# A change to a kernel

A Trainium2 kernel in Tile. Each change is traced through the code before it is run; then its result is given, and at the end why.

## The inputs

From the reference program:

~~~python
D_MODEL = 1024
BATCH = 1
SEQ = 512
DEPTH = 2
CTX_LEN = 256
GRID_W = 64
EPS = 1e-6
N_MOD = 6
N_HEADS = 8
N_KV_HEADS = 2
GQA_GROUP = N_HEADS // N_KV_HEADS
HEAD_DIM = 64
WINDOW = 128
ATTN_BLOCK = 128
ATTN_W = N_HEADS * HEAD_DIM
KV_W = N_KV_HEADS * HEAD_DIM
ROPE_BASE = 10000.0
ROPE_FREQS = HEAD_DIM // 4
POOL_SIZES = (2, 4, 8, 16)
POOL_GROUP_W = 64
POOL_W = len(POOL_SIZES) * POOL_GROUP_W
SGU_CHUNK = 128
SGU_GROUPS = 4
SGU_W = 256
SGU_GROUP_W = SGU_W // SGU_GROUPS
N_BRANCH = 3
Q_OFF = 0
K_OFF = Q_OFF + ATTN_W
V_OFF = K_OFF + KV_W
POOL_OFF = V_OFF + KV_W
SGU_U_OFF = POOL_OFF + POOL_W
SGU_V_OFF = SGU_U_OFF + SGU_W
GATE_OFF = SGU_V_OFF + SGU_W
IN_W = GATE_OFF + N_BRANCH * D_MODEL
PEER_HEADS = 8
PEER_KEYS = 128
PEER_EXPERTS = PEER_KEYS * PEER_KEYS
PEER_KEY_DIM = 256
PEER_HALF = PEER_KEY_DIM // 2
PEER_TOPK = 16
PEER_BLOCK = 128
kernel_name = "hybrid_dit_window_attn_pool_sgu_peer"
_drawn_inputs = setup_inputs
def setup_inputs(seed: int = 0) -> dict:
    key = jax.random.key(seed)
    ks = jax.random.split(key, 24)
    nrm = jax.random.normal
    f32 = jnp.float32
    L, D = DEPTH, D_MODEL
    return {
        "x": nrm(ks[0], (BATCH, SEQ, D), f32),
        "c": nrm(ks[1], (BATCH, D), f32),
        "ctx": nrm(ks[2], (BATCH, CTX_LEN, D), f32),
        "c_ctx": nrm(ks[3], (D,), f32),
        "w_mod": nrm(ks[4], (L, D, N_MOD * D), f32) * (0.5 * D ** -0.5),
        "b_mod": 0.02 * nrm(ks[5], (L, N_MOD * D), f32),
        "g_mix": 1.0 + 0.02 * nrm(ks[6], (L, D), f32),
        "g_ffn": 1.0 + 0.02 * nrm(ks[7], (L, D), f32),
        "w_in": nrm(ks[8], (L, D, IN_W), f32) * D ** -0.5,
        "attn_sink": 0.5 * nrm(ks[9], (L, N_HEADS), f32),
        "pool_w": nrm(ks[10], (L, len(POOL_SIZES), POOL_GROUP_W, POOL_GROUP_W), f32) * POOL_GROUP_W ** -0.5,
        "pool_scale": 1.0 + 0.02 * nrm(ks[11], (L, POOL_W), f32),
        "sgu_w": nrm(ks[12], (L, SGU_GROUPS, SGU_CHUNK, SGU_CHUNK), f32) * SGU_CHUNK ** -0.5,
        "sgu_b": 1.0 + 0.02 * nrm(ks[13], (L, SGU_GROUPS, SGU_CHUNK), f32),
        "w_br_attn": nrm(ks[14], (L, ATTN_W, D), f32) * ATTN_W ** -0.5,
        "w_br_pool": nrm(ks[15], (L, POOL_W, D), f32) * POOL_W ** -0.5,
        "w_br_sgu": nrm(ks[16], (L, SGU_W, D), f32) * SGU_W ** -0.5,
        "w_out": nrm(ks[17], (L, D, D), f32) * D ** -0.5,
        "peer_wq": nrm(ks[18], (L, D, PEER_HEADS * PEER_KEY_DIM), f32) * D ** -0.5,
        "peer_subkeys": nrm(ks[19], (L, PEER_HEADS, 2, PEER_KEYS, PEER_HALF), f32) * PEER_HALF ** -0.5,
        "peer_u": nrm(ks[20], (L, PEER_EXPERTS, D), f32) * D ** -0.5,
        "peer_v": 0.5 * nrm(ks[21], (L, PEER_EXPERTS, D), f32),
        "g_final": 1.0 + 0.02 * nrm(ks[22], (D,), f32),
    }
def setup_inputs(seed=0):
    import zlib
    import numpy as np
    out = dict(_drawn_inputs(seed))
    spreads = {}
    factors = {'g_mix': 4.432,
     'g_ffn': 25.352,
     'attn_sink': 8.0,
     'pool_scale': 5.971,
     'sgu_b': 19.228,
     'g_final': 8.028}
    for name, (base, spread) in spreads.items():
        noise = np.random.default_rng([zlib.crc32(name.encode()), seed]).standard_normal(out[name].shape)
        drawn = base * np.exp(spread * noise) if base else spread * noise
        out[name] = jnp.asarray(drawn.astype(out[name].dtype))
    for name, factor in factors.items():
        out[name] = (out[name] * factor).astype(out[name].dtype)
    return out
~~~

## The kernel

This version passes the check below. Parts that the changes do not touch are left out, as marked.

~~~python
from contextlib import ExitStack
import numpy as np
import concourse.bass as bass
import concourse.tile as tile
from concourse import mybir
from concourse._compat import with_exitstack
F32 = mybir.dt.float32
F32R = mybir.dt.float32r
F16 = mybir.dt.float16
I32 = mybir.dt.int32
U32 = mybir.dt.uint32
AF = mybir.ActivationFunctionType
ALU = mybir.AluOpType
AX = mybir.AxisListType
PSUM = bass.MemoryType.PSUM
DRAM = bass.MemoryType.DRAM
P = 128
D = 1024
NCH = D // P
SEQ = 512
CTX = 256
DEPTH = 2
EPS = 1e-6
NEG = -1e30
FLOW = -3.0e38
NM = 48
NEXP = P * P
SHUF = [(i + 16) % 32 for i in range(32)]
SLOTS = 128
NCAND = 136
GT = 32
GI = 4
GATHERED = (0, 128)
BRANCHES = ((2, "wbrS", 2), (1, "wbrP", 2), (0, "wbrA", 4))
RESIDENT = (40, 48)
RAW = ((3, 3), (3, 3))
class Background:
    def __init__(self):
        self.jobs = []
        self.busy = False
        self.in_order = True
    def add(self, gen, rate):
        job = [gen, rate, 0.0]
        self.jobs.append(job)
        return job
    def step(self, job):
        self.busy = True
        if next(job[0], self) is self:
            self.jobs.remove(job)
        self.busy = False
    def tick(self):
        if self.busy:
            return
        for job in list(self.jobs):
            job[2] += job[1]
            while job[2] >= 1.0 and job in self.jobs:
                job[2] -= 1.0
                self.step(job)
    def drain(self, job):
        while job in self.jobs:
            self.step(job)
@with_exitstack
def tile_backbone(ctx: ExitStack, tc: tile.TileContext, A, out, dbg=None):
    nc = tc.nc
    pe, dve, act, pool, sp = nc.tensor, nc.vector, nc.scalar, nc.gpsimd, nc.sync
    cp = ctx.enter_context(tc.tile_pool(name="const", bufs=1))
    dr = ctx.enter_context(tc.tile_pool(name="scratch", bufs=1, space=DRAM))
    bg = Background()
    A["vf"] = A["v"].rearrange("l i j d -> (l i j) d")
    def const(name, shape, dt, src):
        t = cp.tile(shape, dt, name=name)
        sp.dma_start(t, src)
        return t
    ident = const("ident", [P, P], F32, A["k_ident"])
    identR = cp.tile([P, P], F32R, name="identR")
    dve.tensor_copy(identR, ident)
    mask = cp.tile([P, 384], F32R, name="mask")
    with tc.tile_pool(name="tmp", bufs=1) as tmp:
        mask32 = tmp.tile([P, 384], F32, name="mask32")
        sp.dma_start(mask32, A["k_mask"])
        dve.tensor_copy(mask, mask32)
    io2 = cp.tile([P, P, 2], F16, name="io2")
    pool.iota(io2, pattern=[[1, P], [0, 2]], base=0, channel_multiplier=0, allow_small_or_imprecise_dtypes=True)
    io8 = cp.tile([P, 16, 8], F16, name="io8")
    pool.iota(io8, pattern=[[1, 16], [0, 8]], base=0, channel_multiplier=0, allow_small_or_imprecise_dtypes=True)
    ones = cp.tile([P, 1], F32, name="ones")
    dve.memset(ones, 1.0)
    onesR = cp.tile([P, P], F32R, name="onesR")
    dve.tensor_copy(onesR, ones.to_broadcast([P, P]))
    xT = cp.tile([P, NCH, SEQ], F32, name="xT")
    kcz = cp.tile([P, 2, 2, CTX], F32R, name="kcz")
    dve.memset(kcz.rearrange("p a b t -> p (a b t)").bitcast(F32), 0.0)
    vc = cp.tile([P, 2, P], F32, name="vc")
    gains = const("gains", [P, 5, NCH], F32, A["gains"])
    mod = [cp.tile([P, 2, NM], F32, name=f"mod{l}") for l in range(DEPTH)]
    bm = const("bm", [P, DEPTH, NM], F32, A["bmod"])
    cD = dr.tile([P, NCH, CTX], F32, name="cD")
    ctx_right = ExitStack()
    def load_silu(pl):
        silu = pl.tile([P, 2, D], F32, name="silu", tag="silu", bufs=1)
        sp.dma_start(silu, bass.AP(tensor=A["cond"].tensor, offset=A["cond"].offset, ap=[[0, P], [1, 2 * D]]))
        act.activation(silu, silu, AF.Silu)
        return silu
    cols_in_order = [False]
    def mod_cols(pl, tag, bufs, silu, l, o, conds):
        w = pl.tile([P, D], F32, name="wm", tag=tag, bufs=bufs)
        sp.dma_start(w, A["wmodT"][l, o])
        for cd in conds:
            j = w if cd == conds[-1] else pl.tile([P, D], F32, name="mj", tag="mj", bufs=1)
            ins = dve.tensor_tensor_reduce(out=j, in0=w, in1=silu[:, cd], op0=ALU.mult, op1=ALU.add, scale=1.0,
                                           scalar=bm[:, l, o:o + 1], accum_out=mod[l][:, cd, o:o + 1])
            if l > 0 and bg.busy and cols_in_order[0]:
                tc.keep_in_program_order(ins)
            yield
    def mod_finish(l, cd, part):
        m = mod[l][:, cd]
        if part == 1:
            dve.scalar_tensor_tensor(m[:, 8:16], m[:, 8:16], 1.0, gains[:, l], op0=ALU.add, op1=ALU.mult)
        else:
            dve.tensor_scalar(m[:, 16:24], m[:, 16:24], 0.5, None, op0=ALU.mult)
            dve.scalar_tensor_tensor(m[:, 32:40], m[:, 32:40], 1.0, gains[:, 2 + l], op0=ALU.add, op1=ALU.mult)
    def mods_pe(pl, ps, l, conds):
        for g in range(4):
            o = 8 + 2 * g
            w = pl.tile([P, NCH, 256], F32, name="wmn", tag="wmn", bufs=2)
            sp.dma_start(w, A["wmodN"][g])
            p = ps.tile([P, 256], F32, name="pmod", tag="mm")
            for c in range(NCH):
                pe.matmul(p[:2], conds[:, c], w[:, c], start=c == 0, stop=c == NCH - 1)
            r = pl.tile([2, 256], F32, name="rmod", tag="rmod", bufs=2)
            act.copy(r, p[:2])
            t = ps.tile([P, 2, 2], F32, name="tmod", tag="po", bufs=1)
            for k in range(2):
                pe.transpose(t[:, k], r[:, k * P:(k + 1) * P], ident[:2, :2])
            dve.tensor_tensor(mod[l][:, :, o:o + 2], t.rearrange("p k c -> p c k"),
                              bm[:, l:l + 1, o:o + 2].to_broadcast([P, 2, 2]), op=ALU.add)
            yield
    def mods(pl, tag, bufs, silu, l, cols, conds):
        for o in cols:
            yield from mod_cols(pl, tag, bufs, silu, l, o, conds)
        for cd in conds:
            mod_finish(l, cd, 1 if cols[0] < 16 else 2)
    turn = [0.0, 0.5]
    rawp = [None, 0, 0]
    def raw_pool(es, bufs, parts=2):
        rawp[:] = [es.enter_context(tc.tile_pool(name="wr", bufs=1)), bufs, parts]
    def sub_engine():
        turn[0] += turn[1]
        if turn[0] >= 1.0:
            turn[0] -= 1.0
            return dve
        return pool
    def load_split(src, n, own):
        raw = rawp[0].tile([P, n], F32, name="wraw", tag="wraw", bufs=rawp[1])
        sp.dma_start(raw, src)
        hp_, bufs = (own, 1) if own else (rawp[0], rawp[2])
        hi = hp_.tile([P, n], F32R, name="whi", tag="whi", bufs=bufs)
        lo = hp_.tile([P, n], F32R, name="wlo", tag="wlo", bufs=bufs)
        act.copy(hi, raw)
        sub_engine().tensor_tensor(lo, raw, hi.bitcast(F32), op=ALU.subtract)
        return hi, lo
    class Weights:
        def __init__(self, srcs, ahead=1, own=None):
            self.srcs = list(srcs)
            self.own = own
            self.ahead = ahead
            self.ready = [load_split(*self.srcs.pop(0), own) for _ in range(ahead)]
        def take(self):
            while self.srcs and len(self.ready) <= self.ahead:
                self.ready.append(load_split(*self.srcs.pop(0), self.own))
            got = self.ready.pop(0)
            bg.tick()
            return got
    def split(hi, lo, src):
        act.copy(hi, src)
        dve.tensor_tensor(lo, src, hi.bitcast(F32), op=ALU.subtract)
    def mm3(ps, wh, wl, xh, xl):
        n = len(wh)
        for i in range(n):
            pe.matmul(ps, wh[i], xh[i], start=i == 0, stop=False)
            pe.matmul(ps, wh[i], xl[i], start=False, stop=False)
        for i in range(n):
            pe.matmul(ps, wl[i], xh[i], start=False, stop=i == n - 1)
    def chunks(t, n=NCH, w=P):
        return [t[:, i * w:(i + 1) * w] for i in range(n)]
    def rsqrt(r, v, wk, n):
        y = wk.tile([P, n], F32, name="nr", tag="nr", bufs=2)
        t = wk.tile([P, n], F32, name="nt", tag="nt", bufs=2)
        dve.tensor_scalar(t.bitcast(I32), v.bitcast(I32), 1, None, op0=ALU.arith_shift_right)
        dve.tensor_scalar(y.bitcast(I32), t.bitcast(I32), -1.0, float(0x5F3759DF), op0=ALU.mult, op1=ALU.add)
        for i in range(3):
            dve.scalar_tensor_tensor(t, y, -0.5, y, op0=ALU.mult, op1=ALU.mult)
            dve.tensor_tensor(t, t, v, op=ALU.mult)
            dve.scalar_tensor_tensor(r if i == 2 else y, t, 1.5, y, op0=ALU.add, op1=ALU.mult)
    class Norm:
        def __init__(self, name, T, v, wk, tags, bufs):
            self.nb = T // P
            self.T, self.v, self.wk, self.tags, self.bufs = T, v[:, :self.nb], wk, tags, bufs
            self.r = cp.tile([P, self.nb], F32, name=f"rms{name}")
            self.n = 0
            self.sums = []
        def add(self, x):
            i = self.n % 4
            q = self.wk.tile([P, self.T], F32, name="nsq", tag=self.tags[i > 0], bufs=self.bufs[i > 0])
            act.activation(q, x, AF.Square)
            if i == 0:
                self.sums.append(q)
            elif self.n < NCH - 1:
                (dve if self.n > 3 else pool).tensor_tensor(self.sums[-1], self.sums[-1], q, op=ALU.add)
            else:
                self.sums.append(q)
            self.n += 1
            if self.n == NCH - 1:
                dve.tensor_tensor(self.sums[1], self.sums[1], self.sums[0], op=ALU.add)
            if self.n == NCH:
                for i in (1, 2):
                    for b in range(self.nb):
                        pe.matmul(self.v[:, b:b + 1], self.sums[i][:, b * P:(b + 1) * P], ones, start=i == 1 and b == 0,
                                  stop=i == 2 and b == self.nb - 1)
                dve.tensor_scalar(self.r, self.v, 1.0 / D, EPS, op0=ALU.mult, op1=ALU.add)
                rsqrt(self.r, self.r, self.wk, self.nb)
    def norm(name, x, T, wk, ps, tags, bufs):
        n = Norm(name, T, ps.tile([P, 512], F32, name="nv", tag="mm"), wk, tags, bufs)
        for c in x:
            n.add(c)
        return n.r
    def rstd_bc(r, T, wk, ps, nt):
        nb = T // P
        rh = wk.tile([P, nb], F32R, name="nrh", tag="nrh", bufs=1)
        rl = wk.tile([P, nb], F32, name="nrl", tag="nrl", bufs=1)
        dve.tensor_copy(rh, r)
        dve.tensor_tensor(rl, r, rh.bitcast(F32), op=ALU.subtract)
        dh, dl = (wk.tile([P, nb, P], F32R, name="ndg", tag="at", bufs=nt) for _ in range(2))
# ... lines 234 to 236 left out
        bc = ps.tile([P, T], F32, name="nbc", tag="mm")
        pe.matmul(bc, onesR, dh.rearrange("p b t -> p (b t)"), start=True, stop=False)
        pe.matmul(bc, onesR, dl.rearrange("p b t -> p (b t)"), start=False, stop=True)
        return bc
    def modulate(x, T, r, m, base, hp, wk, ps, nt, into=None):
        bc = rstd_bc(r, T, wk, ps, nt)
        h = None
        if into is None:
            h = hp.tile([P, 2, NCH, T], F32R, name="h", tag="h", bufs=1)
            into = parts(h)
        for c in range(NCH):
            t = wk.tile([P, T], F32, name="nx", tag="at", bufs=nt)
            dve.scalar_tensor_tensor(t, x[c], m[:, base + 8 + c:base + 9 + c], bc, op0=ALU.mult, op1=ALU.mult)
            sh = m[:, base + c:base + c + 1]
            if c % 4 == 1:
                act.activation(t, t, AF.Identity, bias=sh)
                act.copy(into[0][c], t)
                pool.tensor_tensor(into[1][c], t, into[0][c].bitcast(F32), op=ALU.subtract)
            else:
                act.activation(into[0][c], t, AF.Identity, bias=sh)
                dve.scalar_tensor_tensor(into[1][c], t, sh, into[0][c].bitcast(F32), op0=ALU.add, op1=ALU.subtract)
        return h
    def parts(h):
        return [h[:, 0, c] for c in range(NCH)], [h[:, 1, c] for c in range(NCH)]
    def proj(ps, ws, hh, hl, T):
        wh, wl = ws.take()
        p = ps.tile([P, T], F32, name="pj", tag="mm")
        mm3(p, chunks(wh), chunks(wl), hh, hl)
        return p
    def zero_padded(kz, src):
        for k in range(2):
            r = slice(64 * k, 64 * k + 64)
            split(kz[r, k, 0], kz[r, k, 1], src[r])
    def values(ps, l, hh, hl, nb, vN, gv):
        nv = P if gv is None else 384
        pt = []
        for _ in range(nb // 2):
            pc = ps.tile([P, 1024], F32, name="pvv", tag="pc", bufs=2)
            pt += [pc[:, :nv], pc[:, 512:512 + nv]]
        for c2 in range(NCH // 2):
            cc = slice(2 * c2, 2 * c2 + 2)
            raw = rawp[0].tile([P, 2, nv], F32, name="wvr", tag="wraw", bufs=rawp[1])
            sp.dma_start(raw, A["wvs"][l][:, cc, :nv])
            wh = rawp[0].tile([P, 2, nv], F32R, name="wvh", tag="whi", bufs=rawp[2])
            wl = rawp[0].tile([P, 2, nv], F32R, name="wvl", tag="wlo", bufs=rawp[2])
            split(wh, wl, raw)
            for k in range(2):
                c = 2 * c2 + k
                for b in range(nb):
                    s = slice(b * P, (b + 1) * P)
                    pe.matmul(pt[b], hh[c][:, s], wh[:, k], start=c == 0, stop=False)
                    pe.matmul(pt[b], hl[c][:, s], wh[:, k], start=False, stop=False)
                    pe.matmul(pt[b], hh[c][:, s], wl[:, k], start=False, stop=c == NCH - 1)
        for b in range(nb):
            act.copy(vN[:, b], pt[b][:, :P])
            if gv is not None:
                act.activation(gv[:, b], pt[b][:, P:], AF.Gelu_apprx_tanh)
    def ctx_keys_values(l, x, pl, ps, nt):
        h = pl.tile([P, 2, NCH, CTX], F32R, name="hc", tag="mg", bufs=1)
        hh, hl = parts(h)
        modulate(x, CTX, norm("c1", x, CTX, pl, ps, ("rs", "tt"), (2, 3)), mod[l][:, 1], 0, None, pl, ps, nt, into=(hh, hl))
        kc = pl.tile([P, CTX], F32, name="kc", tag="rs", bufs=2)
        act.copy(kc, proj(ps, Weights([(A["winT"][l, 0], D)]), hh, hl, CTX))
        zero_padded(kcz, kc)
        values(ps, l, hh, hl, 2, vc, None)
    def mixer(l, x, r, lat, ps, start=None, clear=None, after_attention=None, finish=None):
        T = SEQ if lat else CTX
        nb = T // P
        m = mod[l][:, 0 if lat else 1]
        with ExitStack() as es:
            raw_pool(es, 3, 2 if lat else 3)
            pl = es.enter_context(tc.tile_pool(name="mx", bufs=1))
            NAT = 4
            h = modulate([x[:, c] for c in range(NCH)], T, r, m, 0, pl, pl, ps, NAT)
            hh, hl = parts(h)
            if start is not None:
                start(pl, ps)
            def wbr(br, wn, nk):
                return [s_ for o in range(NCH) for s_ in ((A["winT"][l, 9 + br * NCH + o], D), (A[wn][l, o], nk * P))]
# ... lines 316 to 319 left out
            vN = pl.tile([P, nb, P], F32, name="vN") if lat else vc
            uv = pl.tile([P, 2, 2 * T], F32, name="uv", tag="yF")
            u = uv[:, 0].rearrange("p (i t) -> p i t", i=2)
            gv = uv[:, 1].rearrange("p (b c) -> p b c", b=nb)
            values(ps, l, hh, hl, nb, vN, gv)
            for i in range(2):
                act.activation(u[:, i], proj(ps, ws, hh, hl, T), AF.Gelu_apprx_tanh)
            vs = pl.tile([P, nb], F32, name="vs")
            for b in range(nb):
                j = pl.tile([P, 256], F32, name="vj", tag="rs", bufs=2)
# ... lines 330 to 335 left out
            sw = pl.tile([P, 4, P], F32, name="sw")
            sp.dma_start(sw, A["sguT"][l])
            sb = pl.tile([P, 2, P], F32, name="sb")
# ... lines 339 to 342 left out
            pw = pl.tile([P, 2, P], F32, name="pw")
# ... lines 344 to 346 left out
                    sp.dma_start(pw[64 * k:64 * k + 64, i, 64 * k:64 * k + 64], A["poolw"][l, 2 * i + k])
            psc = pl.tile([P, 2], F32, name="psc")
            sp.dma_start(psc, A["pscale"][l])
            yp = pl.tile([P, 2, 2, T], F32R, name="yp", tag="yp")
            W = T + 16
            means = []
            for i in range(2):
                z = pl.tile([P, W], F32, name="z", tag="at", bufs=NAT)
                pool.memset(z[:, :8], 0.0)
                pool.memset(z[:, 8 + T:], 0.0)
                act.copy(z[:, 8:8 + T], proj(ps, ws, hh, hl, T))
                inv = pl.tile([P, T], F32, name="inv", tag="tt", bufs=3)
                sp.dma_start(inv, A["k_invl" if lat else "k_invc"][:, i])
                prev, s = z, 1
                for lev in range(2 * i + 2):
                    nxt = pl.tile([P, W], F32, name="zw", tag="at", bufs=NAT)
# ... lines 363 to 375 left out
                d = pl.tile([P, T], F32, name="pd", tag="rs", bufs=2)
                means.append(d)
                pool.tensor_tensor(d, prev[:, 8:8 + T], inv, op=ALU.mult)
                pool.tensor_tensor(d, d, z[:, 8:8 + T], op=ALU.subtract)
            ys = pl.tile([P, 2, 2, T], F32R, name="ys", tag="ys")
            for i in range(2):
                p = ps.tile([P, nb, P], F32, name="pm", tag="mm")
                for b in range(nb):
                    for k in range(2):
                        g = 2 * i + k
                        pe.matmul(p[64 * k:64 * k + 64, b], gv[:, b, 64 * g:64 * g + 64], sw[:, g], start=True, stop=True)
                t = pl.tile([P, T], F32, name="yt", tag="tt", bufs=3)
                dve.tensor_tensor(t.rearrange("p (b q) -> p b q", b=nb), p, sb[:, i:i + 1].to_broadcast([P, nb, P]), op=ALU.add)
                dve.tensor_tensor(t, t, u[:, i], op=ALU.mult)
                split(ys[:, 0, i], ys[:, 1, i], t)
            mg = pl.tile([P, NCH, T], F32, name="mg", tag="mg", bufs=1)
            mr = []
            def branch(br, wn, nk):
                if br == 0:
                    yh = pl.tile([P, 4, T], F32R, name="yh", tag="yp")
                    yl = pl.tile([P, 4, T], F32R, name="yl", tag="ys")
                    for k in range(4):
                        split(yh[:, k], yl[:, k], yF[:, k])
                    y = [yh[:, k] for k in range(4)], [yl[:, k] for k in range(4)]
                else:
                    yy = yp if br == 1 else ys
                    y = [yy[:, 0, k] for k in range(2)], [yy[:, 1, k] for k in range(2)]
                for o in range(NCH):
                    pg = proj(ps, ws, hh, hl, T)
                    th = pl.tile([P, T], F32, name="th", tag="tt", bufs=3)
                    act.activation(th, pg, AF.Tanh, scale=0.5)
                    wh, wl = ws.take()
                    pb = ps.tile([P, T], F32, name="pb", tag="mm")
                    mm3(pb, chunks(wh, nk), chunks(wl, nk), *y)
                    if br == 2:
                        dve.scalar_tensor_tensor(mg[:, o], th, 1.0, pb, op0=ALU.add, op1=ALU.mult)
                    else:
                        t = pl.tile([P, T], F32, name="mt", tag="tt", bufs=3)
                        dve.scalar_tensor_tensor(t, th, 1.0, pb, op0=ALU.add, op1=ALU.mult)
                        (pool if br == 1 or o < 6 else dve).tensor_tensor(mg[:, o], mg[:, o], t, op=ALU.add)
                        if br == 0:
                            split(mr[0][o], mr[1][o], mg[:, o])
                    yield
            def whole(steps):
                for _ in steps:
                    pass
            whole(branch(*BRANCHES[0]))
            for i in range(2):
                p = ps.tile([P, T], F32, name="pp", tag="mm")
                pe.matmul(p, pw[:, i], means[i], start=True, stop=True)
                t = pl.tile([P, T], F32, name="pt", tag="tt", bufs=3)
                act.mul(t, p, psc[:, i:i + 1])
                split(yp[:, 0, i], yp[:, 1, i], t)
            second = branch(*BRANCHES[1])
            if clear is not None:
                clear()
            ea = ExitStack()
            at = ea.enter_context(tc.tile_pool(name="att", bufs=1))
            if lat:
                cos = at.tile([P, T], F32, name="cos")
                sp.dma_start(cos, A["k_cos"])
                sin = at.tile([P, T], F32, name="sin")
                sp.dma_start(sin, A["k_sin"])
            def rope(t):
                s = pl.tile([P, T], F32, name="rs", tag="rs", bufs=2)
                dve.stream_shuffle(s, t, SHUF)
                pool.tensor_tensor(s, s, sin, op=ALU.mult)
                dve.tensor_tensor(t, t, cos, op=ALU.mult)
                dve.tensor_tensor(t, t, s, op=ALU.add)
            kT = at.tile([P, T], F32, name="kT", tag="qT", bufs=2)
            act.copy(kT, proj(ps, ws, hh, hl, T))
            if lat:
                rope(kT)
                kz = at.tile([P, 2, 2, T], F32R, name="kz")
# ... lines 450 to 453 left out
            sk = at.tile([P, 8], F32, name="sk")
            sp.dma_start(sk, bass.AP(tensor=A["sink"].tensor, offset=A["sink"].offset + l * 8, ap=[[0, P], [1, 8]]))
            nsk = at.tile([P, 8], F32, name="nsk")
            dve.tensor_scalar(nsk, sk, -1.0, None, op0=ALU.mult)
            yF = pl.tile([P, 4, T], F32, name="yF", tag="yF")
            def scores(qs2, g, b):
                qs = slice(b * P, (b + 1) * P)
                b0, b1 = (max(b - 1, 0), min(b + 2, nb)) if lat else (0, 0)
                nw = (b1 - b0) * P
                mo = (b0 - b + 1) * P
                segs = [(vN, j, (j - b0) * P) for j in range(b0, b1)] + [(vc, j, nw + j * P) for j in range(2)]
                pr = []
                for kv in range(2):
                    hd = 4 * kv + g
                    s = pl.tile([P, nw + CTX], F32, name="s", tag="at", bufs=NAT)
                    st = at.tile([P, 4], F32, name="st", tag="st", bufs=6)
                    pc = ps.tile([P, 1024], F32, name="pc", tag="pc", bufs=2)
                    def dots(o, kz_, last):
                        pe.matmul(o, qs2[:, 0, qs], kz_[:, 0], start=True, stop=False)
                        pe.matmul(o, qs2[:, 0, qs], kz_[:, 1], start=False, stop=False)
                        pe.matmul(o, qs2[:, 1, qs], kz_[:, 0], start=False, stop=last)
                    if lat:
                        pw_ = pc[:, 512 - nw:512]
                        dots(pw_, kz[:, kv, :, b0 * P:b1 * P], False)
                        pe.matmul(pw_, identR, mask[:, mo:mo + nw], start=False, stop=True)
                    dots(pc[:, 512:512 + CTX], kcz[:, kv], True)
                    sc = pc[:, 512 - nw:512 + CTX]
                    dve.tensor_reduce(st[:, 0:1], sc, axis=AX.X, op=ALU.max, negate=True)
                    dve.tensor_tensor(st[:, 0:1], st[:, 0:1], nsk[:, hd:hd + 1], op=ALU.min)
                    act.activation(s, sc, AF.Exp, bias=st[:, 0:1], accum_out=st[:, 1:2])
# ... lines 484 to 486 left out
                    dg = at.tile([P, P], F32, name="dg", tag="dg", bufs=4)
                    dve.tensor_scalar(dg, ident, st[:, 1:2], None, op0=ALU.mult)
                    pr.append((s, dg))
                return pr, segs, qs
            def weigh(po, pr, segs, qs):
                for n0 in range(0, len(segs), 2):
                    sg = segs[n0:n0 + 2]
                    pt = ps.tile([P, 2, 2, P], F32, name="ptp", tag="mm")
                    for n, (_, _, off) in enumerate(sg):
                        for kv in range(2):
                            s, dg = pr[kv]
                            pe.matmul(pt[:, n, kv], s[:, off:off + P], dg, start=True, stop=True)
                    sT = pl.tile([P, 2, 2, P], F32, name="sT", tag="rs", bufs=2)
                    act.copy(sT[:, :len(sg)], pt[:, :len(sg)])
                    for n, (vv, j, _) in enumerate(sg):
                        for kv in range(2):
                            r = slice(64 * kv, 64 * kv + 64)
                            pe.matmul(po[r, qs], vv[:, j, r], sT[:, n, kv], start=n0 + n == 0, stop=n0 + n == len(segs) - 1)
            def finish_block():
                if last:
                    po, g, *rest = last.pop()
                    weigh(po, *rest)
                    if rest[2].stop == T:
                        act.copy(yF[:, g], po)
            last = []
            for g in range(4):
                q = at.tile([P, T], F32, name="qT", tag="qT", bufs=2)
                act.mul(q, proj(ps, ws, hh, hl, T), 0.125)
                if lat:
                    rope(q)
                qs2 = at.tile([P, 2, T], F32R, name="qs2", tag="qs2", bufs=2)
                split(qs2[:, 0], qs2[:, 1], q)
                finish_block()
                po = ps.tile([P, T], F32, name="po", tag="po", bufs=1)
                for b in range(nb):
# ... lines 522 to 524 left out
                    finish_block()
                    last.append((po, g, *found))
            finish_block()
            whole(second)
            if after_attention is not None:
                after_attention(pl, ps)
            ea.close()
            mp = es.enter_context(tc.tile_pool(name="mr", bufs=1))
            for n in range(2):
                mr.append([mp.tile([P, T], F32R, name=f"mr{n}{o}") for o in range(NCH - 1)]
                          + [pl.tile([P, T], F32R, name="mr", tag="at", bufs=NAT)])
            whole(branch(*BRANCHES[2]))
            mh, ml = mr
            nr = Norm(f"f{l}{int(lat)}", T, ps.tile([P, T], F32, name="nv", tag="po", bufs=1), pl, ("rs", "tt"), (2, 3))
            for o in range(NCH):
                wh, wl = ws.take()
                p = ps.tile([P, T], F32, name="pw_", tag="mm")
# ... lines 542 to 547 left out
    def retrieval(pk, ps, l, h, T, R, sc, nsc, own=None):
        nb = T // P
        hh, hl = parts(h)
        R += [dict(sf=pk.tile([P, 2, 16, 8], F16, name=f"sf{b}"), ts=pk.tile([P, 16, 8], F32, name=f"ts{b}"),
                  tp=pk.tile([P, 16, 8], U32, name=f"tp{b}"), si=pk.tile([P, 2, 16, 8], U32, name=f"si{b}")) for b in range(nb)]
        ws = Weights([(A["wq"][l, n], D) for n in range(16)], 0, own)
        for hd in range(8):
            sbk = pk.tile([P, 2, P], F32, name="sbk", tag="sbk", bufs=2)
            sp.dma_start(sbk, A["subk"][l][:, 2 * hd:2 * hd + 2])
            sv = [pk.tile([P, 2, 16], F32, name="sv", tag=f"sv{b}", bufs=2) for b in range(nb)]
            for p_ in range(2):
                wh, wl = ws.take()
                pq = ps.tile([P, T], F32, name="pq", tag="mm")
                mm3(pq, chunks(wh), chunks(wl), hh, hl)
                q = pk.tile([P, T], F32, name="q", tag="q", bufs=2)
                act.copy(q, pq)
                s = ps.tile([P, nb, P], F32, name="sc", tag=sc, bufs=nsc)
                for b in range(nb):
                    pe.matmul(s[:, b], q[:, b * P:(b + 1) * P], sbk[:, p_], start=True, stop=True)
                for b in range(nb):
                    s2 = pk.tile([P, P], F32, name="s2", tag="s2", bufs=2)
                    si = R[b]["si"][:, p_, :, hd]
                    v = sv[b][:, p_]
                    dve.max(v[:, 0:8], s[:, b])
                    dve.max_index(si[:, 0:8], v[:, 0:8], s[:, b])
                    dve.match_replace(s2, in_to_replace=v[:, 0:8], in_values=s[:, b], imm_value=FLOW)
                    dve.max(v[:, 8:16], s2)
                    dve.max_index(si[:, 8:16], v[:, 8:16], s2)
                if p_ == 0:
                    yield
            for b in range(nb):
                cand = pk.tile([P, NCAND], F32, name="cand", tag="cand", bufs=2)
                v1, v2 = sv[b][:, 0], sv[b][:, 1]
                dve.tensor_tensor(cand[:, :P].rearrange("p (a b) -> p a b", a=8),
                                  v1[:, 0:8].unsqueeze(2).to_broadcast([P, 8, 16]),
                                  v2[:, None, :].to_broadcast([P, 8, 16]), op=ALU.add)
                dve.tensor_scalar(cand[:, P:], v1[:, 8:16], v2[:, 0:1], None, op0=ALU.add)
                c2 = pk.tile([P, NCAND], F32, name="c2", tag="c2", bufs=2)
                ts, tp = R[b]["ts"][:, :, hd], R[b]["tp"][:, :, hd]
                dve.max(ts[:, 0:8], cand)
                dve.max_index(tp[:, 0:8], ts[:, 0:8], cand)
                dve.match_replace(c2, in_to_replace=ts[:, 0:8], in_values=cand, imm_value=FLOW)
                dve.max(ts[:, 8:16], c2)
                dve.max_index(tp[:, 8:16], ts[:, 8:16], c2)
            yield
    def experts(pk, r, nk=16):
        def sm(name, dt=F32, bufs=1):
            return pk.tile([P, SLOTS], dt, name=name, tag=name, bufs=bufs)
# ... lines 596 to 608 left out
        for n, (pos, nm) in enumerate(((a_, "ri"), (b_, "rj"))):
            t = sm(nm)
            for k0 in range(0, 16, nk):
                ks = slice(k0, k0 + nk)
                oh = pk.tile([P, nk, 16, 8], F16, name="loh", tag="loh", bufs=1)
# ... lines 614 to 624 left out
        z = pk.tile([P, 8], F32, name="zz", tag="zz", bufs=2)
# ... lines 626 to 629 left out
    gp = ctx.enter_context(tc.tile_pool(name="gat", bufs=1))
    g4 = [None]
    NG4 = 4
    def gather_prepare(pk, ps, l, r, h, t0, n, slot, nk=16):
        ri, rj, e = experts(pk, r, nk)
        b = dict(n=n, t0=t0, hN=gp.tile([P, D], F32, name="hN", tag=f"hN{slot}"),
                 idx=gp.tile([P, SLOTS], I32, name="idx", tag=f"idx{slot}"),
                 gate=gp.tile([P, SLOTS], F32, name="gate", tag=f"gate{slot}"), dots=gp.tile([P, SLOTS], F32, name="dots", tag="dots"))
        f = pk.tile([P, SLOTS], F32, name="f", tag="hf", bufs=1)
        dve.tensor_scalar(f, ri, float(P), float(l * NEXP), op0=ALU.mult, op1=ALU.add)
        dve.tensor_tensor(b["idx"], f, rj, op=ALU.add)
        dve.tensor_copy(b["gate"], e)
        for half in range(2):
            pt = ps.tile([P, 4, P], F32, name="ph", tag="mm")
            for k in range(4):
                c = 4 * half + k
                pe.matmul(pt[:, k], h[:, 0, c, t0:t0 + P], identR, start=True, stop=False)
                pe.matmul(pt[:, k], h[:, 1, c, t0:t0 + P], identR, start=False, stop=True)
            act.copy(b["hN"][:, half * 512:half * 512 + 512], pt.rearrange("p k d -> p (k d)"))
        return (ri, rj, e), b
    def gather(blocks):
        def rows(table, b, s):
            g = g4[0].tile([P, D], F32, name="g4", tag="g4", bufs=NG4)[:b["n"]]
            pool.indirect_dma_start(out=g, out_offset=None, in_=A[table],
                                    in_offset=bass.IndirectOffsetOnAxis(ap=b["idx"][:b["n"], s:s + 1], axis=0))
            return g
# ... lines 656 to 678 left out
    def gather_add(ps, tag, x, b, m):
        n, t0 = b["n"], b["t0"]
        for half in range(2):
            pt = ps.tile([P, 4, P], F32, name="ga", tag=tag)
            for k in range(4):
                pe.transpose(pt[:, k, :n], b["hN"][:n, (4 * half + k) * P:(4 * half + k + 1) * P], ident[:n, :n])
            for k in range(4):
                c = 4 * half + k
                xs = x[c][:, t0:t0 + n]
                dve.scalar_tensor_tensor(xs, pt[:, k, :n], m[:, 40 + c:41 + c], xs, op0=ALU.mult, op1=ALU.add)
    def peer(l, r, rates):
        n_g = GATHERED[l]
        T = SEQ - n_g
        x, m = xT, mod[l][:, 0]
        gd = dr.tile([T // GT, P // GI, P, GI, GT], F32, name=f"gd{l}")
        ad = dr.tile([P, P, T], F32, name=f"ad{l}")
# ... lines 695 to 697 left out
        def pace(r):
            for job in bg.jobs:
                job[1] = r
# ... lines 701 to 706 left out
        with ExitStack() as es:
            pl = es.enter_context(tc.tile_pool(name="px", bufs=1))
            ps = es.enter_context(tc.tile_pool(name="pps", bufs=3, space=PSUM))
            with tc.tile_pool(name="pn", bufs=1) as pn:
                h = modulate([x[:, c] for c in range(NCH)], SEQ, r, m, 24, pl, pn, ps, 4)
            hh, hl = ([a[:, n_g:] for a in hs] for hs in parts(h))
            cols = pl.tile([P, 4, SEQ], F16, name="cols")
            def activations(*tiles):
# ... lines 715 to 717 left out
                pas = [ps.tile([P, T], F32, name="pa", tag="mm") for _ in tiles]
# ... lines 719 to 728 left out
            with tc.tile_pool(name="pk", bufs=1) as pk, tc.tile_pool(name="pu", bufs=1) as pu:
                def gates(b, res):
                    pt = ps.tile([P, 3, P], F32, name="ptr", tag="sc", bufs=3)
# ... lines 732 to 735 left out
                    gf = pk.tile([P, P], F32, name="gf", tag="lf", bufs=1)
# ... lines 737 to 740 left out
                    for t0 in range(max(b * P, n_g), (b + 1) * P, 8):
                        td = t0 - n_g
                        if td % GT == 0:
                            gs = pu.tile([P, P, GT], F32, name="gs", tag="gs", bufs=2)
                        def oh(nm):
                            return pu.tile([P, 4, P, 2], F16, name=nm, tag=nm, bufs=2)
                        def col(n):
                            return cols[:, n, t0:t0 + 8].rearrange("p (a b) -> p a b", b=2)[:, :, None, :].to_broadcast([P, 4, P, 2])
# ... lines 749 to 754 left out
                        for q in range(2):
                            pg = ps.tile([P, 4, P], F32, name="pg", tag="pg", bufs=2)
                            for k in range(4):
                                a_, b_ = divmod(4 * q + k, 2)
                                pe.matmul(pg[:, k], oj[:, a_, :, b_], oi[:, a_, :, b_], start=True, stop=False)
                                pe.matmul(pg[:, k], ol[:, a_, :, b_], oi[:, a_, :, b_], start=False, stop=True)
                            o = (td + 4 * q) % GT
                            act.mul(gs[:, :, o:o + 4], pg.rearrange("p t i -> p i t"), 1.0 / 1024)
                        if (td + 8) % GT == 0:
                            act.dma_start(gd[td // GT].rearrange("g p i t -> p g i t"), gs.rearrange("p (g i) t -> p g i t", i=GI))
                        yield
                def front():
                    R = []
                    yield from retrieval(pk, ps, l, h, SEQ, R, "sc", 3)
                    for b in range(SEQ // P):
                        n = min(n_g - b * P, P)
                        if n > 0:
                            res, blk = gather_prepare(pk, ps, l, R[b], h, b * P, n, b)
                            blocks.append(blk)
                            own.append(bg.add(gather([blk]), rates[1]))
                        else:
                            res = experts(pk, R[b])
                        if n < P:
                            yield from gates(b, res)
                steps = 16 + (T + P - 1) // P + T // 8
                fj = bg.add(front(), steps / (spilled - 2))
                for i in range(1, spilled):
                    new = [pu.tile([P, T], F32, name="a", tag="a", bufs=2) for _ in range(2 if i == 1 else 1)]
# ... lines 783 to 785 left out
                    if i == 40:
                        pace_ = [j for j in bg.jobs if j is not fj]
                        for j in pace_:
                            j[1] = rates[1]
                bg.drain(fj)
            ar = ctx_right.enter_context(tc.tile_pool(name=f"ar{l}", bufs=1, side="right"))
            ws.ahead = 2
            pace(rates[2])
            for i in range(spilled, P):
                kept[i] = ar.tile([P, T], F32, name=f"a{i}")
                activations(kept[i])
        with tc.tile_pool(name="vx", bufs=2) as vx, tc.tile_pool(name="vps", bufs=1, space=PSUM) as ps:
            pace(rates[3])
            full = [ps.tile([P, SEQ], F32, name=f"acc{c}") for c in range(NCH)]
            acc = [a[:, n_g:] for a in full]
            g = [None]
            def weighted(n):
                i = order[n]
                if n % GI == 0:
                    g[0] = vx.tile([P, T // GT, GI, GT], F32, name="g", tag="g")
# ... lines 806 to 808 left out
                else:
                    a = vx.tile([P, T], F32, name="a2", tag="a2", bufs=3)
                    sp.dma_start(a, ad[i])
                w = vx.tile([P, T], F32, name="w", tag="w")
                dve.tensor_tensor(w.rearrange("p (t s) -> p t s", s=GT), a.rearrange("p (t s) -> p t s", s=GT),
                                  g[0][:, :, i % GI], op=ALU.mult)
                ah = vx.tile([P, T], F32R, name="ah", tag="ah", bufs=3)
                al = vx.tile([P, T], F32R, name="al", tag="al", bufs=3)
# ... lines 817 to 819 left out
            for n in range(P):
# ... lines 821 to 824 left out
                for c in range(NCH):
                    s = slice(c * P, (c + 1) * P)
                    pe.matmul(acc[c], wh[:, s], ah, start=n == 0, stop=False)
                    pe.matmul(acc[c], wh[:, s], al, start=False, stop=False)
                    pe.matmul(acc[c], wl[:, s], ah, start=False, stop=n == P - 1 and not blocks)
            for job in own:
                bg.drain(job)
            for c in range(NCH):
                for b in blocks:
                    pe.matmul(full[c][:, b["t0"]:b["t0"] + b["n"]], b["hN"][:b["n"], c * P:(c + 1) * P], ident[:b["n"], :b["n"]],
                              start=False, stop=True)
                dve.scalar_tensor_tensor(x[:, c], full[c], m[:, 40 + c:41 + c], x[:, c], op0=ALU.mult, op1=ALU.add)
                if c == 0:
                    nr = Norm(f"m{l}", SEQ, full[0], vx, ("w", "a2"), (2, 3))
                nr.add(x[:, c])
        er.close()
        ctx_right.close()
        return nr.r
    cblocks = []
    right = ExitStack()
    hp = right.enter_context(tc.tile_pool(name="hc", bufs=1, side="right"))
    cx = ExitStack()
    cxp = cx.enter_context(tc.tile_pool(name="cx", bufs=1, side="right"))
    cT = cxp.tile([P, NCH, CTX], F32, name="cT")
    sp.dma_start(cT, A["ctxT"])
    eh = ExitStack()
    mps = eh.enter_context(tc.tile_pool(name="mps", bufs=3, space=PSUM))
    with tc.tile_pool(name="m0", bufs=1) as m0:
        conds = m0.tile([P, NCH, 2], F32, name="conds")
# ... lines 854 to 856 left out
        with tc.tile_pool(name="m1", bufs=1, side="right") as m1:
            for half, _ in zip(range(4), mods_pe(m1, mps, 0, conds)):
                for o in (2 * half, 2 * half + 1):
                    for _ in mod_cols(m0, "wm", 3, silu, 0, o, (1, 0)):
                        pass
        for cd in (1, 0):
            mod_finish(0, cd, 1)
        sp.dma_start(xT, A["xT"])
        turn[1] = 0.2
        rx = []
        mj = []
        def rest_of_mods(pl, ps):
            mj.append(bg.add(mods(m0, "wm", 3, silu, 0, range(16, NM), (1, 0)), 1.0))
        def second_layer(pl, ps):
            rx.append(norm("x0", [xT[:, c] for c in range(NCH)], SEQ, m0, ps, ("nsum", "nsq"), (2, 2)))
            bg.drain(mj.pop())
            mj.append(bg.add(mods(m0, "wm", 3, silu, 1, range(16), (1, 0)), 1.5))
        def rest(pl, ps, nt):
            for job in mj:
                bg.drain(job)
        rc = norm("c0", [cT[:, c] for c in range(NCH)], CTX, m0, mps, ("nsum", "nsq"), (2, 2))
        rc = mixer(0, cT, rc, False, mps, start=rest_of_mods, after_attention=second_layer, finish=rest)
    sp.dma_start(cD, cT)
    hc = []
    def context_experts(pk, ps):
        R = []
        yield from retrieval(pk, ps, 0, hc[0], CTX, R, "po", 1, pk)
        for b in range(2):
            cblocks.append(gather_prepare(pk, ps, 0, R[b], hc[0], b * P, P, b, 8)[1])
            yield
    jobs = []
    def find_experts(pl, ps):
        hc.append(modulate([cT[:, c] for c in range(NCH)], CTX, rc, mod[0][:, 1], 24, hp, pl, ps, 4))
        cx.close()
        pk = right.enter_context(tc.tile_pool(name="pkc", bufs=1, side="right"))
        jobs.append(bg.add(context_experts(pk, ps), 1.5))
    def gather_experts():
        bg.drain(jobs.pop())
        right.close()
        g4[0] = ctx.enter_context(tc.tile_pool(name="g4", bufs=1, side="right"))
        jobs.append(bg.add(gather(cblocks), 1.8))
    def dump(k):
        if dbg is not None:
            sp.dma_start(dbg[f"x{k}"], xT)
    turn[1] = 0.4
    def faster(pl, ps):
        jobs[0][1] = 2.6
    r = mixer(0, xT, rx[0], True, mps, start=find_experts, clear=gather_experts, after_attention=faster)
    eh.close()
    dump(1)
    with tc.manual_schedule(engines={mybir.EngineType.Pool}):
        r = peer(0, r, (2.0, 1.6, 2.2, 1.6))
    dump(2)
    def second_context(pl, ps):
        bg.drain(jobs.pop())
        c1 = pl.tile([P, NCH, CTX], F32, name="c1", tag="yp")
        sp.dma_start(c1, cD)
        xs = [c1[:, c] for c in range(NCH)]
        for b in range(2):
            gather_add(ps, "mm", xs, cblocks[b], mod[0][:, 1])
        ctx_keys_values(1, xs, pl, ps, 4)
        cols_in_order[0] = True
        silu = gp.tile([P, 1, D], F32, name="silu", tag="hN1")
        sp.dma_start(silu, bass.AP(tensor=A["cond"].tensor, offset=A["cond"].offset, ap=[[0, P], [1, D]]))
        act.activation(silu, silu, AF.Silu)
        jobs.append(bg.add(mods(g4[0], "g4", NG4, silu, 1, range(16, NM), (0,)), 1.5))
    def all_mods(pl, ps):
        bg.drain(jobs.pop())
    jobs[0][1] = 3.5
    with tc.tile_pool(name="mps", bufs=3, space=PSUM) as mps:
        r = mixer(1, xT, r, True, mps, start=second_context, after_attention=all_mods)
    dump(3)
    with tc.manual_schedule(engines={mybir.EngineType.Pool}):
        r = peer(1, r, (0, 1.2, 1.2, 1.0))
    dump(4)
    with tc.tile_pool(name="fin", bufs=1) as pf, tc.tile_pool(name="fps", bufs=1, space=PSUM) as ps:
        bc = rstd_bc(r, SEQ, pf, ps, 4)
        for c in range(NCH):
            o = pf.tile([P, SEQ], F32, name="o", tag="o", bufs=NCH)
            dve.scalar_tensor_tensor(o, xT[:, c], gains[:, 4, c:c + 1], bc, op0=ALU.mult, op1=ALU.mult)
            sp.dma_start(out[:, c], o)
def _layout(inputs):
    def a(n):
        return np.asarray(inputs[n])
    def cols(v):
        return v.reshape(-1, P).T
    def tiles(w):
        k, o = w.shape
        return w.reshape(k // P, P, o // P, P).transpose(2, 1, 0, 3).reshape(o // P, P, k)
    L = DEPTH
# ... lines 947 to 950 left out
    r = {
        "xT": a("x")[0].T.reshape(NCH, P, SEQ).transpose(1, 0, 2),
        "ctxT": a("ctx")[0].T.reshape(NCH, P, CTX).transpose(1, 0, 2),
        "cond": np.concatenate([a("c")[0], a("c_ctx")]),
        "condT": np.stack([a("c")[0], a("c_ctx")]).reshape(2, NCH, P).transpose(2, 1, 0),
# ... lines 956 to 981 left out
    r["k_cos"] = np.tile(np.stack([cos, cos], 2).reshape(SEQ, 64).T, (2, 1))
    r["k_sin"] = np.tile(np.stack([-sin, sin], 2).reshape(SEQ, 64).T, (2, 1))
    qi, kj = np.arange(P)[:, None], np.arange(384)[None, :]
    r["k_mask"] = np.where(np.abs(kj - 128 - qi) <= 128, 0.0, NEG).astype(f)
    r["k_ident"] = np.eye(P, dtype=f)
    for n, T in (("k_invl", SEQ), ("k_invc", CTX)):
        t = np.arange(T)
        rows = [1.0 / (np.clip(t + s // 2, 0, T) - np.clip(t - s // 2, 0, T)) for s in (2, 4, 8, 16)]
        r[n] = np.repeat(np.stack(rows), 64, 0).reshape(2, P, T).transpose(1, 0, 2).astype(f)
    return {k: np.ascontiguousarray(v) for k, v in r.items()}
def kernel(**inputs):
    import concourse.bacc as _bacc
    from concourse.bass_utils import run_bass_kernel_spmd as _run
    arrays = {f"in_{k}_dram": v for k, v in _layout(inputs).items()}
    nc = _bacc.Bacc("TRN2", target_bir_lowering=False, num_devices=1)
    aps = {k[3:-5]: nc.dram_tensor(k, v.shape, mybir.dt.from_np(v.dtype), kind="ExternalInput").ap() for k, v in arrays.items()}
    out = nc.dram_tensor("out_0_dram", (P, NCH, SEQ), F32, kind="ExternalOutput").ap()
    with tile.TileContext(nc) as tc:
        tile_backbone(tc, aps, out)
    r = _run(nc, [arrays], core_ids=[0])
    o = np.asarray(r.results[0]["out_0_dram"])
    return np.ascontiguousarray(o.transpose(1, 0, 2).reshape(D, SEQ).T)[None]
~~~

## The check

Each version is built for the chip and then run in the instruction-level simulator with its race detector on. The run must end, and the outputs must be finite and agree with the reference within bounds. A version can fail by a data race, a semaphore race, a deadlock, NaN or inf, wrong values, a read of memory that it has not written, or a refusal by the build. The simulator fills memory that was never written with NaN and refuses most reads of bytes that still belong to an earlier tile. Tile gives a tile its slot at its first write; tiles of one tag take their slots in the order in which the code first writes them, while other ready work may be reordered; a deadlock over slots is found when the kernel is built. The race detector takes semaphore waits and drains, with what follows from them, as order. Queue order serves between TensorE's matmuls and transposes, except in the row-tile case below; on another engine it does not order a compute instruction's write after an earlier compute instruction's read, whatever the distance. It also counts as data races, when nothing orders them, two engines on one PSUM bank and 32-partition quadrant, reads included; two matmuls from different row tiles of one tiling mode into one bank and quadrant; and two Pool instructions in which different Q7 cores both read or both write the same 16 partitions, the cores being counted from each operand's start partition. A wait on an engine's compute instruction covers its earlier compute instructions. Most reads of SBUF or PSUM bytes last written under another tensor's name are refused, padding included.

## Change 1, to the kernel above

~~~diff
--- before.py
+++ after.py
@@ -291,15 +291,19 @@
             act.copy(vN[:, b], pt[b][:, :P])
             if gv is not None:
                 act.activation(gv[:, b], pt[b][:, P:], AF.Gelu_apprx_tanh)
-    def ctx_keys_values(l, x, pl, ps, nt):
-        h = pl.tile([P, 2, NCH, CTX], F32R, name="hc", tag="mg", bufs=1)
+    def ctx_keys_values(l, x, pk, ps):
+        h = pk.tile([P, 2, NCH, CTX], F32R, name="hc")
         hh, hl = parts(h)
-        modulate(x, CTX, norm("c1", x, CTX, pl, ps, ("rs", "tt"), (2, 3)), mod[l][:, 1], 0, None, pl, ps, nt, into=(hh, hl))
-        kc = pl.tile([P, CTX], F32, name="kc", tag="rs", bufs=2)
+        r = norm("c1", x, CTX, pk, ps, ("nsum", "nsq"), (2, 2))
+        yield
+        modulate(x, CTX, r, mod[l][:, 1], 0, None, pk, ps, 3, into=(hh, hl))
+        yield
+        kc = pk.tile([P, CTX], F32, name="kc")
         act.copy(kc, proj(ps, Weights([(A["winT"][l, 0], D)]), hh, hl, CTX))
         zero_padded(kcz, kc)
+        yield
         values(ps, l, hh, hl, 2, vc, None)
-    def mixer(l, x, r, lat, ps, start=None, clear=None, after_attention=None, finish=None):
+    def mixer(l, x, r, lat, ps, start=None, settle=None, clear=None, after_attention=None, finish=None):
         T = SEQ if lat else CTX
         nb = T // P
         m = mod[l][:, 0 if lat else 1]
@@ -347,7 +351,6 @@
                     sp.dma_start(pw[64 * k:64 * k + 64, i, 64 * k:64 * k + 64], A["poolw"][l, 2 * i + k])
             psc = pl.tile([P, 2], F32, name="psc")
             sp.dma_start(psc, A["pscale"][l])
-            yp = pl.tile([P, 2, 2, T], F32R, name="yp", tag="yp")
             W = T + 16
             means = []
             for i in range(2):
@@ -420,6 +423,9 @@
                 for _ in steps:
                     pass
             whole(branch(*BRANCHES[0]))
+            if settle is not None:
+                settle()
+            yp = pl.tile([P, 2, 2, T], F32R, name="yp", tag="yp")
             for i in range(2):
                 p = ps.tile([P, T], F32, name="pp", tag="mm")
                 pe.matmul(p, pw[:, i], means[i], start=True, stop=True)
@@ -877,19 +883,19 @@
         rc = norm("c0", [cT[:, c] for c in range(NCH)], CTX, m0, mps, ("nsum", "nsq"), (2, 2))
         rc = mixer(0, cT, rc, False, mps, start=rest_of_mods, after_attention=second_layer, finish=rest)
     sp.dma_start(cD, cT)
-    hc = []
-    def context_experts(pk, ps):
+    def context_experts(ps):
+        h = modulate([cT[:, c] for c in range(NCH)], CTX, rc, mod[0][:, 1], 24, hp, cxp, ps, 3)
+        cx.close()
+        yield
+        pk = right.enter_context(tc.tile_pool(name="pkc", bufs=1, side="right"))
         R = []
-        yield from retrieval(pk, ps, 0, hc[0], CTX, R, "po", 1, pk)
+        yield from retrieval(pk, ps, 0, h, CTX, R, "po", 1, pk)
         for b in range(2):
-            cblocks.append(gather_prepare(pk, ps, 0, R[b], hc[0], b * P, P, b, 8)[1])
+            cblocks.append(gather_prepare(pk, ps, 0, R[b], h, b * P, P, b, 8)[1])
             yield
     jobs = []
     def find_experts(pl, ps):
-        hc.append(modulate([cT[:, c] for c in range(NCH)], CTX, rc, mod[0][:, 1], 24, hp, pl, ps, 4))
-        cx.close()
-        pk = right.enter_context(tc.tile_pool(name="pkc", bufs=1, side="right"))
-        jobs.append(bg.add(context_experts(pk, ps), 1.5))
+        jobs.append(bg.add(context_experts(ps), 1.5))
     def gather_experts():
         bg.drain(jobs.pop())
         right.close()
@@ -907,14 +913,22 @@
     with tc.manual_schedule(engines={mybir.EngineType.Pool}):
         r = peer(0, r, (2.0, 1.6, 2.2, 1.6))
     dump(2)
-    def second_context(pl, ps):
-        bg.drain(jobs.pop())
+    kv = ExitStack()
+    def context_after(pl, pk, ps):
         c1 = pl.tile([P, NCH, CTX], F32, name="c1", tag="yp")
         sp.dma_start(c1, cD)
         xs = [c1[:, c] for c in range(NCH)]
         for b in range(2):
             gather_add(ps, "mm", xs, cblocks[b], mod[0][:, 1])
-        ctx_keys_values(1, xs, pl, ps, 4)
+            yield
+        yield from ctx_keys_values(1, xs, pk, ps)
+    def second_context(pl, ps):
+        bg.drain(jobs.pop())
+        pk = kv.enter_context(tc.tile_pool(name="kvc", bufs=1))
+        jobs.append(bg.add(context_after(pl, pk, ps), 1.0))
+    def context_done():
+        bg.drain(jobs.pop())
+        kv.close()
         cols_in_order[0] = True
         silu = gp.tile([P, 1, D], F32, name="silu", tag="hN1")
         sp.dma_start(silu, bass.AP(tensor=A["cond"].tensor, offset=A["cond"].offset, ap=[[0, P], [1, D]]))
@@ -924,7 +938,7 @@
         bg.drain(jobs.pop())
     jobs[0][1] = 3.5
     with tc.tile_pool(name="mps", bufs=3, space=PSUM) as mps:
-        r = mixer(1, xT, r, True, mps, start=second_context, after_attention=all_mods)
+        r = mixer(1, xT, r, True, mps, start=second_context, settle=context_done, after_attention=all_mods)
     dump(3)
     with tc.manual_schedule(engines={mybir.EngineType.Pool}):
         r = peer(1, r, (0, 1.2, 1.2, 1.0))
~~~

### Trace

1. Hunks in order.
 - `ctx_keys_values` becomes a generator. `hc` moves from `mx` tag `mg` to pool `pk`. The norm uses tags `nsum`/`nsq` (2, 2), `modulate` uses `at` with 3 buffers, and `kc` moves to `pk`. The weights still go through `Weights(...)` and `values`, so through `rawp` tags `wraw`, `whi`, `wlo`.
 - `mixer` gains `settle`, called after the first branch. `yp` is declared after it.
 - `context_experts` now does the `modulate` of `cT` itself, with scratch in `cxp` (3 `at` slots), then closes `cx` and opens `pkc`.
 - `find_experts` only queues the job, at rate 1.5.
 - `second_context` drains the gather, opens `kvc` and queues `context_after` at rate 1.0, with `c1` in `mx` tag `yp`. `context_done` drains it, closes `kvc` and starts the modulation job.
 - The second latent mixer gets `settle=context_done`.

2. Does the moved `modulate` of `cT` run before anything it needs is gone? The first `ws.take()` in mixer 0 (latent) steps the generator once: `modulate`, `cx.close()`, yield. `cT`, `rc` (in `cp`) and `mod[0]` are all live. `h` goes to `hp`, named `h`, 2*8*256*4 = 16384 bytes, as before. `retrieval` receives that `h` directly. Values and names agree.

3. Do three `at` slots suffice in `cxp`? `rstd_bc` takes `dh` and `dl` (two slots, 1 KiB each). `bc` consumes both with matmuls inside the call. `nx` for c=0 takes slot three, and c=1 takes a slot freed by the `bc` matmuls. At c=7 the slots rotate among tiles whose readers are already traced. `t` never outlives its iteration, so nothing waits on a later instruction. Closed by `into[1][c]` being the last reader in each iteration.

4. Is the right-side stack order kept? `hp`, then `cxp`. `cx.close()` runs, then `right.enter_context(... "pkc")`. No other right pool is opened between, since `m1` closed earlier. `gather_experts` drains the job and then closes `right`. Order holds. At 1 KiB each, the three extra `at` slots sit beside the 8 KiB `cT`. Split weights alone give `pkc` 8 KiB, and its `cand`, `si`, `sbk` and `q` tiles come on top. The growth is small.

5. `yp` moved: who reads it before its new place? `branch(*BRANCHES[0])` has br == 2 and takes `ys`. `second` is a generator first advanced after `yp` is assigned and written by `split(yp[:, 0, i], ...)`. In mixer 1, `c1` is 8*256*4 = 8192 bytes and `yp` is 2*2*512*4 = 8192, one slot. The last `c1` reader is the `modulate` in the drained job, traced before `yp` is written. `yh` follows later. No cycle on this tag.

6. `kvc` space: `hc` 16384, `nsum` 2048, `nsq` 2048, `at` 3072, `kc` 1024, plus tiny tiles: about 24.6 KB. It closes before `att` opens at the same place with `cos` and `sin` 4096, `qT` 4096, `kz` 8192, `qs2` 8192, `dg` 2048: 26624 and more. So `kvc` is no larger than what later stands there. LIFO on the left holds: `wr`, `mx`, `kvc`, closed, then `att`.

7. Norm with (2, 2): n=0 and n=4 take `nsum`, the others `nsq`. At n=7 `q` is appended and held until its matmuls in the same call. Each other `nsq` tile is read by the add right after it. No waiting on later code.

8. `hN` reads: `gather_add` reads `cblocks[b]["hN"]` in steps 1 and 2 of the job. The `silu` tile of tag `hN1` is created in `context_done`, after the drain. Peer 0 has `GATHERED[0]` = 0, so it makes no gathered block. Data is intact.

9. Now the background steps against the foreground's weight slots. The printed order in `take` is: fill while `len(self.ready) <= self.ahead`, then `got = self.ready.pop(0)`, then `bg.tick()`, then return. With the class default `ahead=1`, at the tick `ready` holds one split pair and `got` another. Neither has a traced matmul. `raw_pool(es, 3, 2 if lat else 3)` gives `whi` and `wlo` two slots each in the latent mixer. Both slots are occupied by tiles whose matmuls come later in the code.
 The `ws` construction itself lies in the left-out lines 316 to 319. The printed facts in favour of one ahead are the default, and that the earlier background user in this mixer, `retrieval(..., "po", 1, pk)`, was given `own=pk` for its split pairs.

10. Trips of the job at rate 1.0 in mixer 1, one step per take.
 - Takes 1 and 2 (the `u` projections): `gather_add` b=0 and b=1.
 - Take 3 (first pool projection): norm. Take 4: modulate.
 - Take 5, the first gate projection of branch 2 with o=0: `Weights([(A["winT"][l, 0], D)])` with `own` None.
 None of steps 1 to 4 uses `whi`/`wlo`. Step 5 calls `load_split`, which takes `rawp[0]` tiles `whi` and `wlo`. That is a third pair for two slots. Its inner `take` does not tick, because `busy` is set.

11. Can the third pair get a slot? It needs either `got` (the gate weights of o=0) or the ready `wbrS` pair released. `got` is released by the foreground `mm3(p, ...)` in `proj`, where `p` is `ps.tile(..., tag="mm")`. The background `proj` also writes a `p` of tag `mm`, earlier in code order. Tiles of one tag are first written in code order, so the foreground `p` cannot be first written before the background `p`. The background `p` needs the third `whi`. The third `whi` needs `got` released, by matmuls into the foreground `p`. The `wbrS` pair is used later still, by `pb`, also tag `mm`. The cycle closes whatever engine order is chosen. Three `mm` slots do not help, since first-write order, not count, binds.

12. Does the same hold for step 6? `values` in the background takes four `whi`/`wlo` pairs of the same pool while `got` and one ready pair are held; its product goes to `pc`, so the `mm` link is absent there. Step 5 is met first in any case. In the old code this whole routine ran in `start`, outside any tick, so no `got` was pending.

13. Weighing: the moves of `yp`, `cT` and `hc`, and the pool order, close. What remains is the split-weight slots at the fifth take of mixer 1, a cycle found when the kernel is built and independent of timing. The only reservation is the unseen construction of `ws`: zero ahead would leave one slot free. The forecast is a deadlock over slots.

Verdict before the run: it deadlocks (chance of passing: 12 in 100).

### Result

The version deadlocked.

~~~text
DeadlockException: Deadlock detected!
Tile wm_23779 (needed by I-23780, InstDMACopy from kernel.py::107) is waiting for a slot of tag 'g4' of pool 'g4' (bufs=4); all of that tag's slots are held by wm_23644, wm_23696, wm_23699, wm_23743.
Tile whi_23134 (needed by I-23136, InstTensorCopy from kernel.py::159) is waiting for a slot of tag 'whi' (without tag= or offset=, a tile's tag is its name) of pool 'wr' (bufs=2); all of that tag's slots are held by whi_22997, whi_23127.
Tile wvr_23220 (needed by I-23221, InstDMACopy from kernel.py::279) is waiting for a slot of tag 'wraw' of pool 'wr' (bufs=3); all of that tag's slots are held by wraw_23132, wraw_23195, wvr_23202.
If the tiles on a line above must be live at the same time, raise bufs= for their tag or give some of them another tag.
  line 1013, in kernel: with tile.TileContext(nc) as tc:
~~~

## Trying a fix

Step 11 found this: whi_23134 is the background key pair's tile, refused both `whi` slots (bufs=2) by whi_22997 and whi_23127, `got` and the ready pair. The wraw and g4 lines likely follow. The background needs separate split slots; tag `g4`, idle then, costs no space.

~~~diff
--- before.py
+++ after.py
@@ -154,7 +154,7 @@
         raw = rawp[0].tile([P, n], F32, name="wraw", tag="wraw", bufs=rawp[1])
         sp.dma_start(raw, src)
-        hp_, bufs = (own, 1) if own else (rawp[0], rawp[2])
-        hi = hp_.tile([P, n], F32R, name="whi", tag="whi", bufs=bufs)
-        lo = hp_.tile([P, n], F32R, name="wlo", tag="wlo", bufs=bufs)
+        hp_, th_, tl_, bufs = own or (rawp[0], "whi", "wlo", rawp[2])
+        hi = hp_.tile([P, n], F32R, name="whi", tag=th_, bufs=bufs)
+        lo = hp_.tile([P, n], F32R, name="wlo", tag=tl_, bufs=bufs)
         act.copy(hi, raw)
         sub_engine().tensor_tensor(lo, raw, hi.bitcast(F32), op=ALU.subtract)
@@ -268,5 +268,6 @@
             r = slice(64 * k, 64 * k + 64)
             split(kz[r, k, 0], kz[r, k, 1], src[r])
-    def values(ps, l, hh, hl, nb, vN, gv):
+    def values(ps, l, hh, hl, nb, vN, gv, own=None):
+        hp_, th_, tl_, bufs = own or (rawp[0], "whi", "wlo", rawp[2])
         nv = P if gv is None else 384
         pt = []
@@ -278,6 +279,6 @@
             raw = rawp[0].tile([P, 2, nv], F32, name="wvr", tag="wraw", bufs=rawp[1])
             sp.dma_start(raw, A["wvs"][l][:, cc, :nv])
-            wh = rawp[0].tile([P, 2, nv], F32R, name="wvh", tag="whi", bufs=rawp[2])
-            wl = rawp[0].tile([P, 2, nv], F32R, name="wvl", tag="wlo", bufs=rawp[2])
+            wh = hp_.tile([P, 2, nv], F32R, name="wvh", tag=th_, bufs=bufs)
+            wl = hp_.tile([P, 2, nv], F32R, name="wvl", tag=tl_, bufs=bufs)
             split(wh, wl, raw)
             for k in range(2):
@@ -300,8 +301,9 @@
         yield
         kc = pk.tile([P, CTX], F32, name="kc")
-        act.copy(kc, proj(ps, Weights([(A["winT"][l, 0], D)]), hh, hl, CTX))
+        own = (g4[0], "g4", "g4", NG4)
+        act.copy(kc, proj(ps, Weights([(A["winT"][l, 0], D)], 1, own), hh, hl, CTX))
         zero_padded(kcz, kc)
         yield
-        values(ps, l, hh, hl, 2, vc, None)
+        values(ps, l, hh, hl, 2, vc, None, own)
     def mixer(l, x, r, lat, ps, start=None, settle=None, clear=None, after_attention=None, finish=None):
         T = SEQ if lat else CTX
@@ -890,5 +892,5 @@
         pk = right.enter_context(tc.tile_pool(name="pkc", bufs=1, side="right"))
         R = []
-        yield from retrieval(pk, ps, 0, h, CTX, R, "po", 1, pk)
+        yield from retrieval(pk, ps, 0, h, CTX, R, "po", 1, (pk, "whi", "wlo", 1))
         for b in range(2):
             cblocks.append(gather_prepare(pk, ps, 0, R[b], h, b * P, P, b, 8)[1])
~~~

The background key and value pairs take `g4` slots, free because `second_context` has drained the gather, and their readers precede the next foreground `mm` tile. Later `wm` tiles wait only on earlier code. Four slots hold two pairs, and a 4096-byte pair tile equals the slot, so space is unchanged. The raw tiles still share `wraw`, but their splits no longer wait on foreground slots. A second fault behind the deadlock remains possible, as does a space shortfall for `kvc`. Chance of passing: 80 in 100.

The patched version passed the check.

The run confirms that separate slots end the deadlock and that `kvc` fits; the patched version was not run on a chip. The patch cures the fault, and the job stays in the background. The `wm` loads now queue for `g4` slots behind the job's pairs. No run tested the `values` hunk alone. `front` in `peer` still splits in `rawp[0]` during ticks; its `raw_pool` call is left out, and it passes.

## Why change 1 failed

The deciding rule is the check's own: tiles of one tag are first written in the order of the code. A tile written in a tick therefore may not wait for a slot whose release needs later foreground code to write a tile of a tag that the tick can write only after that wait; here that tag is `mm`. In the earlier kernel `ctx_keys_values` ran inside `start`, outside any `take`, so no popped pair was pending.

On a chip. The build stops while the instructions are being ordered, so no program exists and nothing reaches a chip.

The trace in hindsight. Step 11 decided it, on the count of steps 9 and 10: two `whi` slots, four harmless job steps, the third pair at the fifth. Steps 9 to 11 rested on left-out lines for how `ws` is built; "one ahead" was inferred. Two `whi` holders bear that count out and settle the doubt of step 13, since "zero ahead" would have left a slot free. Step 12 named `values` as a later user of the same pool. The patched version still runs `values` in the background, with its split pairs in `g4` slots.

To carry over. When work moves into a background job stepped inside a weight-fetch routine, count the split pairs already popped or prefetched at the tick against `bufs`. Then check whether freeing them needs a tile of a tag that the job also writes earlier in the code.
